# A change to a kernel

A Trainium2 kernel in raw Bass. Each change is traced through the code before it is run; then its result is given, and at the end why.

## The inputs

From the reference program:

~~~python
D_MODEL = 1024
BATCH = 1
SEQ = 256
DEPTH = 2
SSD_HEADS = 16
SSD_HEAD_DIM = 64
SSD_WIDTH = SSD_HEADS * SSD_HEAD_DIM
SSD_GROUPS = 4
SSD_STATE = 128
CONV_K = 4
SSD_CHUNK = 128
CONV_DIM = SSD_WIDTH + 2 * SSD_GROUPS * SSD_STATE
ATT_HEADS = 16
ATT_HEAD_DIM = 64
ATT_WIDTH = ATT_HEADS * ATT_HEAD_DIM
ATT_BRANCHES = ((128, 1), (512, 4), (2048, 16))
BAND_BLOCK = 128
MIX_WIDTH = SSD_WIDTH + ATT_WIDTH
IN_PROJ = SSD_WIDTH + CONV_DIM + SSD_HEADS + 3 * ATT_WIDTH
D_FF = 2816
EPS = 1e-6
DEPTH_2 = 1
CONV_DIM_2 = 512
CONV_WIDTH = 31
GLA_HEADS = 4
GLA_DK = 128
GLA_DV = 256
GLA_LOWRANK = 16
GLA_TAU = 16.0
GLA_CHUNK = 64
QK_DIM = GLA_HEADS * GLA_DK
V_DIM = GLA_HEADS * GLA_DV
N_BRANCH = 2
N_GROUPS = 4
EXPERTS_PER_GROUP = 8
N_EXPERTS = N_GROUPS * EXPERTS_PER_GROUP
TOP_K = 2
D_EXPERT = 512
N_MOD = 6
IN_SIZES = (2 * CONV_DIM_2, QK_DIM, QK_DIM, V_DIM, V_DIM, GLA_LOWRANK, N_BRANCH * D_MODEL)
_drawn_inputs = setup_inputs
def setup_inputs(seed=0):
    out = dict(first_inputs(seed))
    for name, value in second_inputs(seed + 1).items():
        if name != "x":
            out[name + "_2"] = value
    return out
def setup_inputs(seed=0):
    import zlib
    import numpy as np
    out = dict(_drawn_inputs(seed))
    spreads = {}
    factors = {'ffn1_norm': 3.5,
     'd_skip': 5.963,
     'ssd_norm': 3.205,
     'q_norm': 8.0,
     'k_norm': 8.0,
     'ffn2_norm': 5.293,
     'b_ada_2': 4.612,
     'g_norm1_2': 6.376,
     'b_dw_2': 64.0,
     'g_conv_ln_2': 64.0,
     'b_conv_ln_2': 200.0,
     'b_conv_pw_2': 157.92,
     'w_a2_2': 3.524,
     'b_a2_2': 34.582,
     'g_gla_norm_2': 8.0,
     'g_norm2_2': 5.044,
     'b_router_g_2': 22.965,
     'b_router_e_2': 80.078}
    for name, (base, spread) in spreads.items():
        noise = np.random.default_rng([zlib.crc32(name.encode()), seed]).standard_normal(out[name].shape)
        drawn = base * np.exp(spread * noise) if base else spread * noise
        out[name] = __import__('jax').numpy.asarray(drawn.astype(out[name].dtype))
    for name, factor in factors.items():
        out[name] = (out[name] * factor).astype(out[name].dtype)
    return out
~~~

## The kernel

This version passes the check below. Parts that the changes do not touch are left out, as marked.

~~~python
import itertools
from contextlib import ExitStack
import concourse.bass as bass
from concourse import mybir
import numpy as np
F32 = mybir.dt.float32
F32R = mybir.dt.float32r
U32 = mybir.dt.uint32
ALU = mybir.AluOpType
ACT = mybir.ActivationFunctionType
AX_X = mybir.AxisListType.X
P = 128
SEQ = 256
NT = SEQ // P
D = 1024
KD = D // P
# ... lines 17 to 24 left out
CONV_K = 4
XBC = 2048
NX = XBC // P
# ... lines 28 to 53 left out
CAP = 64
# ... lines 55 to 59 left out
K_ID, K_TRI, K_NEG, K_CNT, K_IOTA = 0, 128, 256, 640, 1024
N_CONST = 1088
def constants():
# ... lines 63 to 69 left out
    iota = np.broadcast_to(np.arange(CAP) + 1.0, (P, CAP))
# ... lines 71 to 97 left out
def two_blocks(nc, d, out):
# ... lines 99 to 122 left out
    fills += [(("pwa", 0), 1), (("pwb", 0), 1), (("pwa", 1), 1), (("pwb", 1), 1), ("ygla", 4), (("norm", U1 + 1), 4), ("router", 2),
              ("count", 1), ("moe", 7 + EXPERTS // 2 * 16)]
    slots += [("win2", N_PROJ2), ("pw", 2), ("glao", 4), ("wout2", 4), ("moe", EXPERTS * CPE)]
    rows_d += [("moe", EXPERTS * CPE)]
    BLOCKS = ("xbc", "z", "qk", "v", "qk2", "v2", "pc", "r", "gates", "ygla", "pwb")
    FILL, RING, ROWD = Order(fills), Order(slots), Order(rows_d)
    AF = attention_fills()
    ctx = ExitStack()
    with ctx:
        def sb(name, shape, dt=F32):
            return ctx.enter_context(nc.sbuf_tensor(name, shape, dt))
        def sem(name):
            return ctx.enter_context(nc.semaphore(name))
# ... lines 136 to 139 left out
        A_V2, A_PC, A_RT, A_OSQ = 6144, 8192, 10240, 26368
        rings = SLOTS * SLOT + SLOTS * SLOT_D
        with nc.sbuf_tensor("pad_v2", [P, rings + A_V2], F32), nc.sbuf_tensor("in_v2", [P, KD, SEQ], F32R) as in_v2, \
                nc.sbuf_tensor("in_pc", [P, KD, SEQ], F32R) as in_pc, \
                nc.sbuf_tensor("in_rT", [P, KD, SEQ], F32R) as in_rT, \
                nc.sbuf_tensor("pad_osq", [P, A_OSQ - A_RT - KD * SEQ], F32), \
# ... lines 146 to 149 left out
        low_at = [0]
        def beside(to):
            if to > low_at[0]:
                sb(f"pad{to}", [P, to - low_at[0]])
            low_at[0] = to
        def over(name, shape):
            low_at[0] += int(np.prod(shape))
            return sb(name, [P] + shape, F32R)
        A_HIGH = 2 * 2 * SEQ + NT * D
        A_HID = A_HIGH + NX * (SEQ + CONV_K - 1) + NX * SEQ + 3 * NT * D
        A_X = A_HIGH + NX * (SEQ + CONV_K - 1) + NX * SEQ + 4 * NT * D
        beside(2 * 2 * SEQ)
        ue = over("ue", [KD, 2, 2 * CAP])
        assert low_at[0] == A_HIGH
        high_b = over("high_b", [SLOTS, SLOT])
        high_r = over("high_r", [SLOTS, SLOT_D])
        A_OUT = low_at[0]
        beside(A_HID)
# ... lines 168 to 173 stand in the diff
        xnT = sb("xnT", [P, KD, SEQ])
        konst = sb("konst", [P, N_CONST])
        ones = sb("ones", [P, P])
# ... lines 177 to 191 left out
        at = [0]
        def part(shape):
            n = int(np.prod(shape))
            v = arena[:, at[0]:at[0] + n]
            at[0] += n
            if len(shape) == 2:
                v = v.rearrange("p (a b) -> p a b", a=shape[0])
            elif len(shape) == 3:
                v = v.rearrange("p (a b c) -> p a b c", a=shape[0], b=shape[1])
            return v
        stat = sb("stat", [P, 64])
        ss, std, rstd, half_rstd = stat[:, 0:2], stat[:, 2:4], stat[:, 4:6], stat[:, 6:8]
        gate_s = part([2, SEQ])
        hid = part([2, SEQ])
        xsc = part([NT, D])
        yatt = xsc
        here = at[0]
        xraw = part([NX, SEQ + CONV_K - 1])
        after = at[0]
        at[0] = here
        xtok = part([NT, D])
        xdt = part([NT, D])
        at[0] = max(after, at[0])
        here = at[0]
        xc = part([NX, SEQ])
        after = at[0]
        at[0] = here
        xdec = part([D])
        prev = part([GROUPS, BLK])
        at[0] = after
        z = part([NT, D])
# ... lines 223 to 244 left out
        at[0] = 2 * 2 * SEQ + NT * D
# ... lines 246 to 257 left out
        here = at[0]
        lev_e = part([2, GH * SEQ])
        lev_qk = part([2, GH * SEQ])
        at[0] = here
        merged = part([KD, SEQ])
        at[0] = here + 4 * GH * SEQ
# ... lines 264 to 266 left out
        assert at[0] == A_OSQ
# ... lines 268 to 272 left out
        assert at[0] <= ARENA, at[0]
# ... lines 274 to 276 left out
        u2h = ue[:, :, :, :].rearrange("p a b c -> p a (b c)")
# ... lines 278 to 287 left out
        shrow = lev_qk[:, 1, :]
        rows_d2 = nc.dram_tensor("rows_scratch", [PIECES * KD + 3 * KD, P], F32, kind="Internal").ap()
        at[0] = here + 4 * GH * SEQ + 2 * GH * P + GH * P + KD * SEQ
        y2 = part([NT, D])
        rowf = part([3, D])
        assert at[0] <= ARENA, at[0]
        at[0] = A_X + 2 * KD * SEQ
        routed = part([NT * D])
        rt = [0]
        def route(n, t=NT):
            rt[0] += t * n
            return routed[:, rt[0] - t * n:rt[0]].rearrange("p (t e) -> p t e", t=t)
        EP = EXPERTS + 2
# ... lines 301 to 312 stand in the diff
        selT = part([SEQ])
        assert at[0] <= A_HID
        gate_e = arena[:, 0:2 * SEQ]
# ... lines 316 to 318 left out
        lo_rows = xnT[:, :, :].rearrange("p a b -> p (a b)")[:, 0:D]
# ... lines 320 to 326 left out
        acc = ctx.enter_context(nc.psum_tensor("acc", [P, NT, D], F32))
# ... lines 328 to 340 left out
        filled = sem("filled")
        drained = [sem(f"drained{b}") for b in range(4)]
# ... lines 343 to 403 left out
        rows_out = sem("rows_out")
        garow_in = sem("garow_in")
# ... lines 406 to 411 stand in the diff
        mask_ready = sem("mask_ready")
        flag_ready = sem("flag_ready")
        sel_ready = sem("sel_ready")
        selw_ready = sem("selw_ready")
# ... lines 416 to 420 left out
        hid_high = sem("hid_high")
        hid_low = sem("hid_low")
# ... lines 423 to 429 stand in the diff
        dve_step = sem("dve_step")
        act_step = sem("act_step")
# ... lines 432 to 434 left out
        def wait_filled(eng, m):
            eng.wait_ge(filled, fill_count(m))
# ... lines 437 to 442 left out
        def bank_of(m):
            return misc[:, m % 4, :]
# ... lines 445 to 450 left out
        def expert_part(a, x):
            return a[:, (RING["moe"] + x) % SLOTS, :].rearrange("p (k f) -> p k f", k=KH)
        X_SPLIT = 4
        SPLIT = [(RING[k], uses) for k, uses in slots if k[0] == "ffn" or k == "moe"]
# ... lines 455 to 467 left out
        def pair_rows(half, c):
            return ring_d[:, (ROWD["moe"] + c) % SLOTS, :]
        def pair_freed(half, x):
            return freed[(RING["moe"] + x) % SLOTS]
        def pair_freed_d(half, c):
            return freed_d[(ROWD["moe"] + c) % SLOTS]
        def wait_pair(eng, half, i, x):
            n = RING["moe"] + 4 * half + x
# ... lines 476 to 491 left out
        M0 = FILL["moe"] + 7
        JOINED, OUT, TOKENS = (2, 11), (5, 14), (9, 10, 12, 13)
# ... lines 494 to 496 left out
        def wait_pair_drained(eng, i, j):
            eng.wait_ge(drained[(M0 + j) % 4], i * 4 + ((M0 + j) // 4 + 1))
        def wait_pair_filled(eng, i, k):
            eng.wait_ge(filled, i * FILLS + (FILLED0 + k))
# ... lines 501 to 511 left out
        def by_part(a):
            return a.rearrange("p (q k) -> p k q", k=KD)
        def token(t):
            return u2[:, t, :].rearrange("p (k q) -> p k q", k=KD)
        block = ctx.enter_context(nc.Block())
        @block.sync
        def _(sp):
# ... lines 519 to 603 left out
            def load_expert(e, x, w):
                claim(RING["moe"], e, x)
                sp.dma_start(expert_part(ring, x), w[bass.ds(e * D, D), :].rearrange("(p k) f -> p k f", p=P)
                             [:, x % 2 * KH:(x % 2 + 1) * KH, :]).then_inc(loaded[(RING["moe"] + x) % SLOTS], LOAD)
# ... lines 608 to 614 left out
        def _(pe):
# ... lines 616 to 627 left out
            def turn(m0, src, groups):
                for q in groups:
# ... lines 630 to 635 left out
                    mm.then_inc(filled, 1)
# ... lines 637 to 655 left out
            def gate_up(m0, n0, i, c, u=None):
# ... lines 657 to 667 left out
                mm.then_inc(filled, 1)
# ... lines 669 to 744 left out
            def ssd_and_projections(l, a):
# ... lines 746 to 767 left out
                mm.then_inc(filled, 1)
                project(l, FILL["z", l, 0], 0)
                pe.wait_ge(xc_ready, 4 * l + 2)
                for q in range(4):
# ... lines 772 to 775 left out
                    mm.then_inc(filled, 1)
# ... lines 777 to 780 left out
                mm.then_inc(filled, 1)
# ... lines 782 to 786 left out
                pe.matmul(b[:, 32:48], ones[:, :], adt[:, 0:HEADS], start=True, stop=True).then_inc(filled, 1)
                project(l, FILL["z", l, 3], 3)
                pe.wait_ge(xc_ready, 4 * (l + 1))
                for c in range(NT):
# ... lines 791 to 794 left out
                    mm.then_inc(filled, 1)
# ... lines 796 to 804 left out
                for s in range(8):
# ... lines 806 to 812 left out
                    mm.then_inc(filled, 1)
# ... lines 814 to 823 left out
                for q in range(2):
# ... lines 825 to 829 left out
                    mm.then_inc(filled, 1)
# ... lines 831 to 833 left out
                for q in range(2):
# ... lines 835 to 839 left out
                    mm.then_inc(filled, 1)
                project(l, FILL["v", l, 3], 15)
            def attention_and_out(l, a):
                m0 = FILL["att", l]
                n0 = RING["wout", l]
                def scores(h):
# ... lines 846 to 849 left out
                    pe.matmul(b[:, P:3 * P], q[:, P:SEQ], k, start=True, stop=True).then_inc(filled, 1)
                def turn_weights(h):
# ... lines 852 to 855 left out
                    mm.then_inc(filled, 1)
# ... lines 857 to 910 left out
            def modulation(p):
# ... lines 912 to 915 left out
                mm.then_inc(filled, 1)
            def w_in2():
# ... lines 918 to 921 left out
                mm.then_inc(filled, 1)
                for j in range(4):
                    cols_split(FILL["qk2", j], j)
                    if j == 0:
                        wait_drained(pe, FILL["a1"])
                        for q in range(2):
# ... lines 928 to 932 left out
                            mm.then_inc(filled, 1)
# ... lines 934 to 952 left out
            def pairs(k):
# ... lines 954 to 958 left out
                for t in range(NT):
# ... lines 960 to 968 left out
                    mm.then_inc(filled, 1)
            def cross():
# ... lines 971 to 976 left out
                mm.then_inc(filled, 1)
            def attended():
# ... lines 979 to 984 left out
                for h in range(GH):
# ... lines 986 to 993 left out
                    mm.then_inc(filled, 1)
            def squares():
                pe.wait_ge(o_sq, 1)
                for q in range(2):
# ... lines 998 to 1002 left out
                    mm.then_inc(filled, 1)
            def moment(k, name, src):
# ... lines 1005 to 1008 left out
                mm.then_inc(filled, 1)
            def conv_branch():
                pe.wait_ge(zs_ready, 1)
                for j in range(2):
# ... lines 1013 to 1015 left out
                    for q in range(2):
# ... lines 1017 to 1022 left out
                        mm.then_inc(freed[n % SLOTS] if q else filled, 1)
# ... lines 1024 to 1026 left out
            def turned_columns():
# ... lines 1028 to 1030 left out
                pe.transpose(b[0:3 * KD, P:2 * P], gains[:, :, :].rearrange("p a b -> p (a b)"), ident)\
                    .then_inc(filled, 1)
# ... lines 1033 to 1036 left out
                mm.then_inc(filled, 1)
            def w_out2():
# ... lines 1039 to 1053 left out
                for r in range(2):
                    n = RING["wout2"] + r
                    parts_in(r)
                    for kk in range(2):
                        for c in range(2):
                            mm = part_of(r, kk, c)
                    mm.then_inc(freed[n % SLOTS], 1)
                for c in range(2):
                    for r in range(2, 4):
# ... lines 1063 to 1065 left out
                        for kk in range(2):
                            mm = part_of(r, kk, c)
# ... lines 1068 to 1078 left out
            def router():
                banks = [claim_bank(FILL["router"] + t) for t in range(NT)]
                for k in range(KD):
                    if k % 2 == 0:
                        wait_drained(pe, FILL["norm", U1 + 1] + k // 2)
                    for t in range(NT):
                        mm = pe.matmul(banks[t][:, 0:N_GROUPS + EXPERTS], xnT[:, k, t * P:(t + 1) * P], wr[:, k, :],
                                       start=(k == 0), stop=(k == KD - 1))
                        if k == KD - 1:
                            mm.then_inc(filled, 1)
            def count():
# ... lines 1090 to 1095 left out
                pe.matmul(b[:, 2 * EXPERTS:3 * EXPERTS], ones[:, :], chosen[:, 1, :], start=False, stop=True)\
                    .then_inc(filled, 1)
            def gathered_experts():
                def claim3(i, j):
# ... lines 1100 to 1113 stand in the diff
                        for x in range(2 * g, 2 * g + 2):
                            wait_pair_split(pe, low_in, half, i, x)
                            for kk in range(KH):
                                k = x % 2 * KH + kk
                                pe.matmul(b, ue[:, k, half, :], expert_part(high_b, x)[:, kk, :], start=(k == 0),
                                          stop=False)
                                mm = pe.matmul(b, ue[:, k, half, :], expert_part(ring_low, x)[:, kk, :], start=False,
                                               stop=(k == KD - 1))
                            mm.then_inc(pair_freed(half, x), 1)
                def joined(i, half, j):
                    for q in range(2):
                        wait_pair_drained(pe, i, j + q)
                    b = claim3(i, JOINED[half])
                    for g in range(2):
                        for c in range(CPE):
                            at_ = (g * CPE + c) * CAP
                            mm = pe.matmul(b[:, at_:at_ + CAP], both[:, g, c * P:(c + 1) * P], join,
                                           start=True, stop=True)
                    mm.then_inc(filled, 1)
                def down_e(i, half, j):
                    banks = [claim3(i, j + c) for c in range(2)]
                    for c in range(CPE):
                        wait_pair_split_d(pe, low_in_d, half, i, c)
                        s = (ROWD["moe"] + c) % SLOTS
                        for cc in range(2):
                            cs = slice(cc * 512, (cc + 1) * 512)
                            pe.matmul(banks[cc], he[half][:, c, :], ring_d_low[:, s, cs], start=(c == 0), stop=False)
                            mm = pe.matmul(banks[cc], he[half][:, c, :], high_r[:, s, cs], start=False,
# ... lines 1142 to 1144 left out
                            elif c == CPE - 1:
                                mm.then_inc(filled, 1)
                def scatter(i, tokens=range(NT), last=False):
                    for j in (-2, -1):
                        wait_pair_drained(pe, i, j)
                    for t in tokens:
                        for c in range(2):
                            mm = pe.matmul(acc[:, t, c * 512:(c + 1) * 512], selT[:, t * P:(t + 1) * P],
                                           out_e[:, c * 512:(c + 1) * 512], start=False, stop=True,
                                           skip_group_check=True)
                        if last:
# ... lines 1156 to 1162 stand in the diff
                        wait_pair_drained(pe, i, j - 16)
                    gate_up_e(i, 0, 0)
                    scatter(i, [0])
                    joined(i, 0, 0)
                    scatter(i, [1])
                    pe.wait_ge(selw_ready, i + 1)
                    for t in range(NT):
                        pe.transpose(claim3(i, 3 + t)[:, 0:P], selw[:, t, :], ident).then_inc(filled, 1)
# ... lines 1171 to 1174 left out
                    gather(i, range(0, 2))
                    joined(i, 1, 7)
                    gather(i, range(2, 4))
# ... lines 1178 to 1180 left out
            def experts():
                m0 = FILL["moe"] + 4
                def gate_up8(i, c):
                    b = claim8(i, c)
                    half, turn_, cc = c // CPE % 2, i + c // 8, c % CPE
                    for g in range(2):
                        for x in range(2 * g, 2 * g + 2):
# ... lines 1188 to 1190 left out
                            for kk in range(KH):
                                k = x % 2 * KH + kk
                                mm = pe.matmul(b[:, g * SEQ:(g + 1) * SEQ], w[:, kk, cc * P:(cc + 1) * P],
# ... lines 1194 to 1196 left out
                    mm.then_inc(filled, 1)
# ... lines 1198 to 1225 left out
                for q in range(4):
                    wait_drained(pe, FILL["moe"] + q)
# ... lines 1228 to 1231 left out
            def params():
                pe.wait_ge(params_in, N_PARAMS * 16)
                for i, n in enumerate((N_COLA, N_COLA, P, N_COLC)):
                    b = claim_bank(FILL["params"] + i)
                    pe.transpose(b[:, 0:n], rows[0:n, i, :], ident[0:n, 0:n]).then_inc(filled, 1)
# ... lines 1237 to 1271 left out
        def _(pool):
            def load(p, k):
                w, col = (d["w_ada_2"][0], p * D) if p < 6 else (d["w_ada_f_2"], (p - 6) * D)
                pool.dma_start(w_ada[:, k % 2, :], w[k * P:(k + 1) * P, col:col + D]).then_inc(ada_in[k % 2], 16)
# ... lines 1276 to 1279 left out
            pool.dma_start(wdt[:, :, :, :].rearrange("p l k h -> p (l k) h"),
                          d["w_in"][:, :, D + XBC:D + XBC + HEADS].rearrange("l (k p) h -> p (l k) h", p=P)).then_inc(params_in, 16)
# ... lines 1282 to 1309 left out
            for p in range(PIECES):
                for k in range(KD):
# ... lines 1312 to 1314 left out
                    if k == 0:
                        if p:
                            pool.wait_ge(filled, fill_count(FILL["mod", p - 1]))
# ... lines 1318 to 1341 left out
            for t in range(NT):
                pool.tensor_tensor(token(t), by_part(x[:, t, :]), by_part(g1row), ALU.mult).then_inc(gained, 1)
# ... lines 1344 to 1347 left out
        def _(act):
# ... lines 1349 to 1375 left out
            def rms(u, after_it):
# ... lines 1377 to 1381 left out
                act.activation(row_rstd[:, :], acc[:, 0, 0:SEQ], ACT.Copy).then_inc(row_ready, 1)
            def high_block(n0, i, j):
                s = (n0 + j) % SLOTS
                act.wait_ge(loaded[s], i * LOAD + LOAD * ((n0 + j) // SLOTS + 1))
                act.activation(high_b[:, s, :], ring[:, s, :], ACT.Copy).then_inc(high_in[s], 1)
            def high_rows(d0, i, c):
                s = (d0 + c) % SLOTS
                act.wait_ge(loaded_d[s], i * LOAD + LOAD * ((d0 + c) // SLOTS + 1))
                act.activation(high_r[:, s, :], ring_d[:, s, :], ACT.Copy).then_inc(high_in_d[s], 1)
# ... lines 1391 to 1402 left out
            def gate(m0, i, j):
                act.wait_ge(filled, i * 4 + fill_count(m0 + j))
# ... lines 1405 to 1430 left out
            def ssd_and_projections(l):
# ... lines 1432 to 1436 left out
                act.activation(xh[:, :, :], xnT[:, :, :], ACT.Copy).then_inc(xs_high, 1)
                def high_w_block(b):
# ... lines 1439 to 1442 left out
                    act.activation(high_w(b), ring[:, n % SLOTS, :], ACT.Copy).then_inc(high_in[n % SLOTS], 1)
# ... lines 1444 to 1491 left out
                for j in range(4):
# ... lines 1493 to 1498 left out
                    if j == 1:
                        for q in range(2):
                            m = FILL["state", l] + q
                            wait_filled(act, m)
                            act.activation(prev[:, 2 * q:2 * q + 2, :], bank_of(m).rearrange("p (a b) -> p a b", a=2),
                                           ACT.Copy).then_inc(drained[m % 4], 1)
# ... lines 1505 to 1513 left out
            def attention(l):
                m0 = FILL["att", l]
                scale = HD ** -0.5
                def values_turned(q):
                    m = m0 + AF["Y", q]
                    wait_filled(act, m)
                    act.activation(yT[:, KD + 2 * q:KD + 2 * q + 2, :], bank_of(m).rearrange("p (a b) -> p a b", a=2),
                                   ACT.Copy).then_inc(drained[m % 4], 1)
                for h in range(HEADS + 2):
# ... lines 1523 to 1528 left out
                    if h >= 2:
# ... lines 1530 to 1534 left out
                        act.activation(pT[:, hh % 2, :], bank_of(m)[:, 0:3 * P], ACT.Copy).then_inc(pt_ready, 1)
# ... lines 1536 to 1545 left out
            def w_in2():
                m, n0 = FILL["a1"], RING["win2"]
                wait_filled(act, m)
                act.activation(a1T[0:RANK, :], bank_of(m)[0:RANK, 0:SEQ], ACT.Copy).then_inc(drained[m % 4], 1)
# ... lines 1550 to 1566 left out
                act.activation(u2h, xnT[:, :, :], ACT.Copy).then_inc(u2_high, 1)
# ... lines 1568 to 1596 left out
                for h in range(GH):
                    m = FILL["o"] + h
                    wait_filled(act, m)
                    act.activation(oT[:, 2 * h:2 * h + 2, :], bank_of(m).rearrange("p (a b) -> p a b", a=2),
                                   ACT.Copy).then_inc(drained[m % 4], 1)
# ... lines 1602 to 1624 left out
                act.activation(u2h, oT, ACT.Copy).then_inc(u2_high, 1)
                for b in range(17, 25):
                    high(b)
            def gathered_experts():
                def high(i, half, x):
                    n = RING["moe"] + 4 * half + x
                    s = n % SLOTS
                    wait_pair(act, half, i, x)
                    act.activation(high_b[:, s, :], ring[:, s, :], ACT.Copy).then_inc(high_in[s], 1)
                def high_d(i, half, c):
                    s = (ROWD["moe"] + c) % SLOTS
                    wait_pair_d(act, half, i, c)
                    act.activation(high_r[:, s, :], ring_d[:, s, :], ACT.Copy).then_inc(high_in_d[s], 1)
                def copy3(i, j, dst, src):
                    act.activation(dst, src, ACT.Copy).then_inc(drained[(M0 + j) % 4], 1)
                def gate3(i, half):
                    wait_pair_filled(act, i, F_JOINED[half])
                    act.activation(gate_e[:, half * BLK:(half + 1) * BLK], bank_of(M0 + JOINED[half])[:, 0:BLK],
                                   ACT.Silu).then_inc(gate_ready, 1)
                def products(i, half, j):
                    for g in range(2):
                        wait_pair_read(act, half, i, 2 * g + 1)
                        copy3(i, j + g, both[:, g, :], bank_of(M0 + j + g))
                def outs3(i, half):
                    rows_, other = (slice(h * CAP, (h + 1) * CAP) for h in (half, 1 - half))
                    for c in range(2):
# ... lines 1651 to 1654 left out
                        j = OUT[half] + c
                        act.activation(lo_rows[rows_, c * 512:(c + 1) * 512], bank_of(M0 + j)[other, :], ACT.Copy)\
                            .then_inc(lo_ready, 1)
# ... lines 1658 to 1666 stand in the diff
                    if part_:
                        for c in range(CPE):
                            high_d(i, 0, c)
                        products(i, 0, 0)
                def until_down(i):
                    high(i, 1, 0)
                    gate3(i, 0)
                    high(i, 1, 1)
                    for t in range(NT):
                        wait_pair_filled(act, i, F_CHOICE[t])
                        copy3(i, 3 + t, selT[:, t * P:(t + 1) * P], bank_of(M0 + 3 + t)[:, 0:P])
                    for x in range(2, 4):
                        high(i, 1, x)
                def from_down(i, last):
                    act.activation(stat[:, 60:62], konst[:, K_CNT:K_CNT + 2], ACT.Silu)
                    outs3(i, 0)
# ... lines 1683 to 1693 stand in the diff
                    outs3(i, 1)
                    if not last:
                        high(i + 1, 0, 3)
# ... lines 1697 to 1699 left out
                tokens(0, range(4), -1)
# ... lines 1701 to 1708 left out
            def experts():
                m0 = FILL["moe"] + 4
                for q in range(4):
                    wait_filled(act, FILL["moe"] + q)
                    act.activation(xnT[:, 2 * q:2 * q + 2, :], bank_of(FILL["moe"] + q)
                                   .rearrange("p (a b) -> p a b", a=2), ACT.Copy)\
                        .then_inc(drained[(FILL["moe"] + q) % 4], 1)
# ... lines 1716 to 1722 left out
            for l in range(DEPTH):
# ... lines 1724 to 1729 left out
                if not l:
                    for i, dst in enumerate((cola[:, 0, :], cola[:, 1, :], colb[:, :], colc[:, :])):
                        m = FILL["params"] + i
                        wait_filled(act, m)
                        act.activation(dst, bank_of(m)[:, 0:dst.shape[1]], ACT.Copy).then_inc(drained[m % 4], 1)
# ... lines 1735 to 1749 left out
            act.activation(modt[0:PIECES * KD, 0:P], bank_of(m)[0:PIECES * KD, 0:P], ACT.Copy)
            act.activation(modt[0:3 * KD, P:2 * P], bank_of(m)[0:3 * KD, P:2 * P], ACT.Copy)\
# ... lines 1752 to 1756 left out
            turned(FILL["norm", U1 + 1], range(4), xnT, 0, lambda k: gains[:, 1, k:k + 1])
            act.wait_ge(var_ready, U1 + 2)
            act.activation(std, ss, ACT.Sqrt).then_inc(std_ready, 1)
# ... lines 1760 to 1765 stand in the diff
                if x_ == 1:
                    act.wait_ge(rt_in, 1)
                    act.activation(rt_ge, rt_gd, ACT.Exp)
# ... lines 1769 to 1783 left out
        def _(dve):
# ... lines 1785 to 1791 left out
            def link(ins):
                after_step(step(ins))
            def turned(m0, groups, dst, first, gain, shift=None):
                for q in groups:
                    wait_filled(dve, m0 + q)
                    b = bank_of(m0 + q)
                    for kk in range(2):
                        k = 2 * q + kk
                        src = b[:, kk * SEQ:(kk + 1) * SEQ]
# ... lines 1801 to 1805 left out
            def rms(u):
# ... lines 1807 to 1810 left out
                dve.tensor_scalar(ss, ss, 1.0 / D, EPS, ALU.mult, ALU.add).then_inc(var_ready, 1)
                dve.wait_ge(std_ready, u + 1)
                link(dve.reciprocal(rstd, std))
# ... lines 1814 to 1859 left out
            def ffn(f, u):
# ... lines 1861 to 1864 left out
                def chunk(i, j, more_):
                    dve.wait_ge(filled, i * 4 + fill_count(m0 + j))
# ... lines 1867 to 1900 left out
            def ssd_and_projections(l):
                n0 = RING["win", l]
                rms(3 * l + 1)
                def low_w_block(b):
                    n = n0 + 8 + b
                    wait_split(dve, high_in, n)
                    dve.tensor_tensor(ring_low[:, n % SLOTS, :], ring[:, n % SLOTS, :],
                                      high_w(b).bitcast(F32), ALU.subtract).then_inc(low_in[n % SLOTS], 1)
# ... lines 1909 to 2022 left out
                def squares(part_, t):
                    if t == 0:
                        for j in range(4):
                            wait_drained(dve, FILL["qk", l, 4 * part_ + j])
# ... lines 2027 to 2303 left out
            def merge():
# ... lines 2305 to 2319 left out
                for q in range(4):
# ... lines 2321 to 2329 left out
                    dve.tensor_tensor(merged_l[:, ks, :], merged[:, ks, :], merged_h[:, ks, :].bitcast(F32),
                                      ALU.subtract).then_inc(merged_ready, 1)
# ... lines 2332 to 2335 left out
                dve.tensor_tensor(join, ident[:, 0:CAP], ident[:, CAP:P], ALU.add).then_inc(zero_ready, 1)
# ... lines 2337 to 2354 left out
            def routing():
                n36 = N_GROUPS + EXPERTS
                for t in range(NT):
                    m = FILL["router"] + t
                    wait_filled(dve, m)
                    dve.scalar_tensor_tensor(out=logit[:, t, :], in0=bank_of(m)[:, 0:n36], scalar=rstd[:, t:t + 1],
# ... lines 2361 to 2364 left out
                def first_max(score, width, top, mark):
                    link(dve.tensor_reduce(top, score, AX_X, ALU.max))
                    link(dve.tensor_tensor(mark, score, top.to_broadcast([P, NT, width]), ALU.is_equal))
                    link(dve.tensor_tensor(mark, mark, rank[:, 0:width].unsqueeze(1).to_broadcast([P, NT, width]),
                                           ALU.mult))
                    link(dve.tensor_reduce(rt_r, mark, AX_X, ALU.max))
                    link(dve.tensor_tensor(mark, mark, rt_r.to_broadcast([P, NT, width]), ALU.is_equal))
                first_max(lg, N_GROUPS, rt_mg, rt_og)
                link(dve.tensor_scalar(rt_pen, rt_og, -NEG, NEG, ALU.mult, ALU.add))
                for t in range(NT):
                    s = step(dve.tensor_tensor(
                        cand[:, t, :].rearrange("p (g e) -> p g e", g=N_GROUPS),
                        le[:, t, :].rearrange("p (g e) -> p g e", g=N_GROUPS),
                        rt_pen[:, t, :].unsqueeze(2).to_broadcast([P, N_GROUPS, PER_GROUP]), ALU.add))
# ... lines 2379 to 2384 left out
                dve.tensor_tensor(rt_gd, lg, rt_mg.to_broadcast([P, NT, N_GROUPS]), ALU.subtract)
                dve.tensor_tensor(rt_pd, rt_m2, rt_m1, ALU.subtract).then_inc(rt_in, 1)
            def weighing():
# ... lines 2388 to 2391 left out
                cv = comb[:, :, 0:EXPERTS]
                for t in range(NT):
                    link(dve.scalar_tensor_tensor(out=cv[:, t, :], in0=mark2[:, t, :], scalar=rt_pe[:, t, :],
                                                  in1=mark1[:, t, :], op0=ALU.mult, op1=ALU.add))
# ... lines 2396 to 2403 stand in the diff
                b = bank_of(m)
                link(dve.tensor_reduce(number[:, 0, :], b[:, 2 * EXPERTS:3 * EXPERTS], AX_X, ALU.max))
                dve.tensor_scalar(flag[:, :], number[:, 0, :], CAP + 0.5, None, ALU.is_lt).then_inc(flag_ready, 1)
# ... lines 2407 to 2409 left out
            def gathered_experts():
                g0 = 2 * DEPTH * NF
                iota = konst[:, K_IOTA:K_IOTA + CAP]
                def both_of(a, e):
                    two = a[:, :, e:e + 2] if isinstance(e, int) else a[:, :, bass.ds(e, 2)]
                    return two.unsqueeze(3).to_broadcast([P, NT, 2, CAP])
# ... lines 2416 to 2426 stand in the diff
                    dve.tensor_tensor(ring_low[:, s, :], ring[:, s, :], high_b[:, s, :].bitcast(F32), ALU.subtract)\
                        .then_inc(low_in[s], 1)
                def low_d(i, half, c):
                    wait_pair_split_d(dve, high_in_d, half, i, c)
                    s = (ROWD["moe"] + c) % SLOTS
                    dve.tensor_tensor(ring_d_low[:, s, :], ring_d[:, s, :], high_r[:, s, :].bitcast(F32),
                                      ALU.subtract).then_inc(low_in_d[s], 1)
                def hidden_e(i, half):
                    j = JOINED[half]
                    hs = slice(half * CAP, (half + 1) * CAP)
# ... lines 2437 to 2439 left out
                    dve.tensor_tensor(hid_e[:, :, hs], by_chunk(bank_of(M0 + j)[:, BLK:2 * BLK]),
                                      by_chunk(gate_e[:, half * BLK:(half + 1) * BLK]), ALU.mult)\
                        .then_inc(drained[(M0 + j) % 4], 1)
                    wait_pair_drained(dve, i, j)
                    ls = slice((1 - half) * CAP, (2 - half) * CAP)
                    dve.tensor_copy(he[half][:, :, hs], hid_e[:, :, hs]).then_inc(hid_high, 1)
                    dve.wait_ge(hid_high, i * 2 + (g0 + half + 1))
                    dve.tensor_tensor(he[half][:, :, ls], hid_e[:, :, hs], he[half][:, :, hs].bitcast(F32),
                                      ALU.subtract).then_inc(hid_low, 1)
                def outs(i, half):
                    rows_ = slice(half * CAP, (half + 1) * CAP)
                    for c in range(2):
                        cs = slice(c * 512, (c + 1) * 512)
                        dve.wait_ge(lo_ready, i * 4 + (2 * half + c + 1))
# ... lines 2454 to 2467 stand in the diff
                    if outs_of is not None:
                        outs(outs_of, 1)
                    for c in range(CPE):
                        low_d(i, 0, c)
                def pair(i, last):
# ... lines 2473 to 2480 left out
                    for x in range(2, 4):
                        low(i, 1, x)
# ... lines 2483 to 2503 stand in the diff
                first_weights(0)
                with dve.Fori(0, EXPERTS // 2 - 1) as i:
                    pair(i, False)
                pair(EXPERTS // 2 - 1, True)
                for t in range(NT):
                    dve.wait_ge(scattered, t + 1)
                    for c in range(2):
                        cs = slice(c * 512, (c + 1) * 512)
                        ins = dve.tensor_tensor(y2[:, t, cs], acc[:, t, cs], rowf[:, 0, cs], ALU.mult)
                    ins.then_inc(y_ready, 1)
            def experts():
                m0, g0 = FILL["moe"] + 4, 2 * DEPTH * NF
# ... lines 2516 to 2523 left out
                def add_expert(i, half):
                    dve.wait_ge(acc_free, i * 2 + (A1 + 1 + half))
                    wait_pair_summed(dve, half, i, CPE - 1)
                    for t in range(NT):
                        for c in range(2):
                            cs = slice(c * 512, (c + 1) * 512)
                            e = i * 2 + half
                            w = comb[:, t, e:e + 1] if isinstance(e, int) else comb[:, t, bass.ds(e, 1)]
                            ins = dve.scalar_tensor_tensor(out=y2[:, t, cs], in0=acc[:, t, cs], scalar=w,
                                                           in1=y2[:, t, cs], op0=ALU.mult, op1=ALU.add)
# ... lines 2534 to 2539 stand in the diff
                    hidden8(0, c)
                with dve.Fori(0, EXPERTS // 2 - 1) as i:
# ... lines 2542 to 2553 left out
                for t in range(NT):
                    dve.tensor_tensor(y2[:, t, :], y2[:, t, :], rowf[:, 0, :], ALU.mult).then_inc(y_ready, 1)
            def final():
                for t in range(NT):
                    dve.wait_ge(y_ready, t + 1)
                    link(dve.tensor_tensor(x[:, t, :], x[:, t, :], y2[:, t, :], ALU.add))
                    link(dve.tensor_tensor_reduce(xsc[:, t, :], x[:, t, :], x[:, t, :], 1.0, 0.0,
                                                  ALU.mult, ALU.add, ss[:, t:t + 1]))
                    dve.tensor_scalar(ss[:, t:t + 1], ss[:, t:t + 1], 1.0 / D, EPS, ALU.mult, ALU.add)\
                        .then_inc(var_ready, 1)
                for t in range(NT):
                    dve.wait_ge(std_ready, U1 + 3 + t)
                    link(dve.reciprocal(rstd[:, t:t + 1], std[:, t:t + 1]))
                    link(dve.scalar_tensor_tensor(out=xsc[:, t, :], in0=x[:, t, :], scalar=rstd[:, t:t + 1],
# ... lines 2568 to 2649 left out
~~~

## The check

Each version is built for the chip and then run in the instruction-level simulator with its race detector on. The run must end, and the outputs must be finite and agree with the reference within bounds. A version can fail by a data race, a semaphore race, a deadlock, NaN or inf, wrong values, a read of memory that it has not written, or a refusal by the build. The simulator fills memory that was never written with NaN and refuses most reads of bytes that still belong to an earlier tile.

## Change 1, to the kernel above

~~~diff
--- before.py
+++ after.py
@@ -168,6 +168,9 @@
         hidh, hidl = over("hidh", [2, SEQ]), over("hidl", [2, SEQ])
         beside(A_X)
         xh, xl = over("xh", [KD, SEQ]), over("xl", [KD, SEQ])
+        beside(A_X + 2 * KD * SEQ + NT * D)
+        sel = over("sel", [NT, 2 * CAP])
+        A_JOIN = low_at[0]
         beside(ARENA)
         x = sb("x", [P, NT, D])
         x_rows = x[:, :, :]
@@ -301,12 +304,14 @@
         comb, place = route(EP), route(EP)
         logit = route(N_GROUPS + EXPERTS)
         number = route(1)
-        at[0] = A_X
-        u2 = part([NT, D])
-        sel = part([NT, 2 * CAP])
+        at[0] = A_JOIN
+        join = part([CAP])
+        assert at[0] <= A_OSQ
+        u2 = y2
+        uh, ul = (a[:, :, :].rearrange("p a b -> p (a b)").rearrange("p (t d) -> p t d", t=NT) for a in (xh, xl))
+        at[0] = A_HID + 4 * SEQ
         both = part([2, 2 * BLK])
-        join = part([CAP])
-        assert at[0] <= A_X + 2 * KD * SEQ
+        assert at[0] <= A_X
         at[0] = A_OUT
         out_e = part([D])
         selw = part([NT, 2 * CAP])
@@ -406,6 +411,9 @@
         rows_in = sem("rows_in")
         gained = sem("gained")
         zeroed = sem("zeroed")
+        u2_rows = sem("u2_rows")
+        uh_ready = sem("uh_ready")
+        ul_ready = sem("ul_ready")
         rt_in = sem("rt_in")
         rt_exp = sem("rt_exp")
         y_final = sem("y_final")
@@ -423,7 +431,6 @@
         xs_high = sem("xs_high")
         xs_low = sem("xs_low")
         xh_ready = sem("xh_ready")
-        ue_high = sem("ue_high")
         y_ready = sem("y_ready")
         scattered = sem("scattered")
         lo_ready = sem("lo_ready")
@@ -1100,14 +1107,22 @@
                     wait_pair_drained(pe, i, j - 4)
                     return bank_of(M0 + j)
                 def gather(i, groups, before=0):
-                    for q in groups:
-                        b = claim3(i, TOKENS[q] - before)
-                        for kk in range(2):
-                            k = 2 * q + kk
-                            for t in range(NT):
-                                mm = pe.matmul(b[:, kk * P:(kk + 1) * P], u2[:, t, k * P:(k + 1) * P], sel[:, t, :],
-                                               start=(t == 0), stop=(t == NT - 1))
-                        mm.then_inc(filled, 1)
+                    banks = {}
+                    for part_, rows_ in enumerate((uh, ul)):
+                        if before and part_ and groups[0] == 0:
+                            pe.wait_ge(ul_ready, NT)
+                        for q in groups:
+                            if not part_:
+                                banks[q] = claim3(i, TOKENS[q] - before)
+                            b = banks[q].rearrange("p (k h s c) -> p k s h c", k=2, h=2, s=2)
+                            for kk in range(2):
+                                k = 2 * q + kk
+                                for t in range(NT):
+                                    mm = pe.matmul(b[:, kk, part_], rows_[:, t, k * P:(k + 1) * P],
+                                                   sel[:, t, :].rearrange("p (h c) -> p h c", h=2),
+                                                   start=(t == 0), stop=(t == NT - 1))
+                            if part_:
+                                mm.then_inc(filled, 1)
                 def gate_up_e(i, half, j):
                     for g in range(2):
                         b = claim3(i, j + g)
@@ -1156,7 +1171,8 @@
                             mm.then_inc(scattered, 1)
                 g0 = 2 * DEPTH * NF
                 pe.wait_ge(sel_ready, 1)
-                gather(0, range(4), 16)
+                gather(0, range(0, 2), 16)
+                gather(0, range(2, 4), 16)
                 pe.wait_ge(zero_ready, 1)
                 with pe.Fori(0, EXPERTS // 2) as i:
                     for j in TOKENS:
@@ -1658,9 +1674,8 @@
                 def tokens(i, groups, turn_=0):
                     for q in groups:
                         wait_pair_filled(act, i, F_TOKENS[q] if turn_ == 0 else q - 3)
-                        act.activation(ue[:, 2 * q:2 * q + 2, :, 0:CAP],
-                                       bank_of(M0 + TOKENS[q])[:, 0:2 * P].rearrange("p (a b c) -> p a b c", a=2, b=2),
-                                       ACT.Copy).then_inc(ue_high, 1)
+                        act.activation(ue[:, 2 * q:2 * q + 2, :, :].rearrange("p a b c -> p (a b c)"),
+                                       bank_of(M0 + TOKENS[q]), ACT.Copy).then_inc(drained[(M0 + TOKENS[q]) % 4], 1)
                 def first_weights(i, part_):
                     for x in ((0,), (2, 3))[part_]:
                         high(i, 0, x)
@@ -1683,11 +1698,11 @@
                     for c in range(CPE):
                         high_d(i, 1, c)
                     products(i, 1, 7)
+                    tokens(i, (0, 1))
+                    gate3(i, 1)
                     if not last:
                         high(i + 1, 0, 0)
-                    tokens(i, range(2))
-                    gate3(i, 1)
-                    tokens(i, range(2, 4))
+                    tokens(i, (2, 3))
                     if not last:
                         for x in range(1, 3):
                             high(i + 1, 0, x)
@@ -1760,6 +1775,10 @@
             act.activation(stat[:, 58:60], konst[:, K_CNT:K_CNT + 2], ACT.Exp)
             wait_slot_read(act, RING["wout2"] + 3)
             for x_ in range(4):
+                if x_ == 2:
+                    for t in range(NT):
+                        act.wait_ge(u2_rows, t + 1)
+                        act.activation(uh[:, t, :], u2[:, t, :], ACT.Copy).then_inc(uh_ready, 1)
                 n = RING["moe"] + x_
                 act.wait_ge(loaded[n % SLOTS], LOAD * (n // SLOTS + 1))
                 act.activation(high_b[:, n % SLOTS, :], ring[:, n % SLOTS, :], ACT.Copy).then_inc(high_in[n % SLOTS], 1)
@@ -2396,8 +2415,8 @@
                     link(dve.tensor_scalar(cv[:, t, :], cv[:, t, :], rt_m[:, t, :], None, ALU.mult))
             def token_rows(t):
                 dve.wait_ge(gained, t + 1)
-                link(dve.scalar_tensor_tensor(out=token(t), in0=token(t), scalar=rstd[:, t:t + 1],
-                                              in1=by_part(shrow), op0=ALU.mult, op1=ALU.add))
+                dve.scalar_tensor_tensor(out=token(t), in0=token(t), scalar=rstd[:, t:t + 1],
+                                         in1=by_part(shrow), op0=ALU.mult, op1=ALU.add).then_inc(u2_rows, 1)
             def placing():
                 m = FILL["count"]
                 wait_filled(dve, m)
@@ -2416,11 +2435,11 @@
                 def by_half(a):
                     return a.rearrange("p t (h c) -> p t h c", h=2)
                 def choose(e):
-                    dve.tensor_tensor(by_half(sel), iota.unsqueeze(1).unsqueeze(1).to_broadcast([P, NT, 2, CAP]),
+                    dve.tensor_tensor(by_half(sel[:, :, :]), iota.unsqueeze(1).unsqueeze(1).to_broadcast([P, NT, 2, CAP]),
                                       both_of(place, e), ALU.is_equal).then_inc(sel_ready, 1)
                 def weigh(e, i):
                     dve.wait_ge(sel_ready, i + 1)
-                    dve.tensor_tensor(by_half(selw), by_half(sel), both_of(comb, e), ALU.mult).then_inc(selw_ready, 1)
+                    dve.tensor_tensor(by_half(selw), by_half(sel[:, :, :].bitcast(F32)), both_of(comb, e), ALU.mult).then_inc(selw_ready, 1)
                 def low(i, half, x):
                     wait_pair_split(dve, high_in, half, i, x)
                     s = (RING["moe"] + x) % SLOTS
@@ -2454,14 +2473,6 @@
                         j = OUT[half] + c
                         dve.tensor_tensor(out_e[rows_, cs], bank_of(M0 + j)[rows_, :], lo_rows[rows_, cs], ALU.add)\
                             .then_inc(drained[(M0 + j) % 4], 1)
-                def tokens(i, groups):
-                    for q in groups:
-                        dve.wait_ge(ue_high, i * 4 + (4 + q + 1))
-                        j = TOKENS[q]
-                        dve.tensor_tensor(ue[:, 2 * q:2 * q + 2, :, CAP:2 * CAP],
-                                          bank_of(M0 + j)[:, 0:2 * P].rearrange("p (a b c) -> p a b c", a=2, b=2),
-                                          ue[:, 2 * q:2 * q + 2, :, 0:CAP].bitcast(F32), ALU.subtract)\
-                            .then_inc(drained[(M0 + j) % 4], 1)
                 def first_weights(i, outs_of=None):
                     for x in range(1, 4):
                         low(i, 0, x)
@@ -2483,21 +2494,21 @@
                     outs(i, 0)
                     for c in range(CPE):
                         low_d(i, 1, c)
-                    tokens(i, range(2))
                     hidden_e(i, 1)
                     if not last:
                         low(i + 1, 0, 0)
-                    tokens(i, range(2, 4))
                     if last:
                         outs(i, 1)
                     else:
                         first_weights(i + 1, i)
                 choose(0)
+                for t in range(NT):
+                    dve.wait_ge(uh_ready, t + 1)
+                    dve.tensor_tensor(ul[:, t, :], u2[:, t, :], uh[:, t, :].bitcast(F32), ALU.subtract)\
+                        .then_inc(ul_ready, 1)
                 weighing()
                 weigh(0, 0)
-                tokens(-1, range(1))
                 low(0, 0, 0)
-                tokens(-1, range(1, 4))
                 for j in (-5, -2, -1):
                     wait_pair_drained(dve, 0, j - 4)
                     dve.nop().then_inc(drained[(M0 + j) % 4], 1)
@@ -2534,6 +2545,8 @@
                     return ins
                 weighing()
                 dve.nop().then_inc(sel_ready, 1)
+                dve.wait_ge(uh_ready, NT)
+                wait_filled(dve, FILL["moe"] + 3)
                 dve.memset(y2.rearrange("p a b -> p (a b)"), 0.0).then_inc(zero_ready, 1)
                 dve.wait_ge(zero_ready, 2)
                 for c in range(CPE):
~~~

### Trace

1. The hunks, in order.
- Allocation: `sel` becomes an F32R tensor `[NT, 2 * CAP]` after a pad, and `A_JOIN` follows it.
- Views: `join` moves to `A_JOIN`, `u2` becomes `y2`, `uh, ul` are views of `xh, xl`, and `both` moves to `A_HID + 4 * SEQ`.
- Semaphores: `u2_rows`, `uh_ready` and `ul_ready` are added; `ue_high` goes.
- PE `gather`: two passes (`uh`, then `ul`) into 64-column pieces of each bank, with one wait on `ul_ready`.
- PE start: the initial gather is split into groups 0..1 and 2..3.
- ACT `tokens`: copies the whole bank to `ue` and increments `drained`.
- ACT `from_down`: tokens (0,1) and `gate3` move ahead of `high(i + 1, 0, 0)`.
- ACT before the experts: at `x_ == 2` it waits on `u2_rows` and writes `uh`.
- DVE: `token_rows` increments `u2_rows`; `choose` and `weigh` use the new `sel`; `tokens` is removed; `ul` is formed after `choose(0)`; the dense path gains two waits before `memset(y2)`.

2. Space. A_HIGH = 1024 + 2048 = 3072. A_HID = 3072 + 4144 + 4096 + 6144 = 17456 and A_X = 19504. `xh` is 19504..21552 and `xl` is 21552..23600. `routed` is 23600..25648, `sel` 25648..25904 and `join` 25904..25968, under A_OSQ = 26368. `both` is 18480..19504, ending exactly at A_X, and `hidh`/`hidl` end at 18480. Both asserts hold, and the new views are disjoint from one another. Earlier tenants of those words, and of `y2`, are partly in lines left out.

3. Is the new matmul legal and correctly shaped? `uh`/`ul` and `sel` are all F32R. The bank's 512 words are viewed as k=2, h=2, s=2, c=64. `b[:, kk, part_]` is `[P, 2, 64]` with stride 128 between halves, and `sel[:, t, :]` viewed as (h c) gives the same `[2, 64]`. The flat order k, h, s, c matches `ue[k, half, 0:64]` high and `ue[k, half, 64:128]` low, so ACT's flat 512-word copy lands correctly.

4. Could `start=(t == 0)` destroy an earlier piece? The PSUM page of the Trainium skill says the first matmul of a group clears the written bits of the whole bank, not its data. Each (kk, part) group runs t=0 then t=1 before the next starts, and the columns are disjoint. A later start clears bits of a finished piece that is not added to again. Values stand: `sel` has at most one 1 per column, so a piece is a selected row of `uh` or of `ul`.

5. Banks. TOKENS are 9, 10, 12, 13, which modulo 4 (relative to M0) are 1, 2, 0, 1. In the initial gather, fills -7 and -6 are claimed, both passes run, and `filled` rises twice. Only then is fill -3 (bank 1 again) claimed, which waits for ACT to drain -7. ACT's q=0 copy needs only the first group's `filled`. The split prevents a cycle. In-loop groups are already pairs: 9 and 10, then 12 and 13.

6. `filled` still rises once per q in the order q0..q3, because the increment sits in the second pass. `drained` for these fills now comes from ACT. Could it mix with DVE's nops? The nop for -2 on bank 2 waits for the drain of -6, and the nop for -1 on bank 3 waits for -5. Each fill is claimed after the previous drain of its bank, so the increments are ordered.

7. The removed `ue_high` and DVE `tokens`: no printed wait on `ue_high` remains. Readers of `ue` rely on `for j in TOKENS: wait_pair_drained(pe, i, j - 16)`, and one ACT instruction now writes both halves before that increment. For overwriting `ue`, ACT's `products(i, 1, 7)` first waits for reads of x = 1 and x = 3, the last `gate_up_e` reads of half 1. Ordered.

8. ACT reordering: `gate3(i, 1)` needs PE's `joined(i, 1, 7)`, which follows gather of 0..1 and ACT's products. Fill 13 needs drain 9, which ACT gives in `tokens(i, (0, 1))` before it waits for q=2, 3. No cycle appears.

9. `u2` to `uh` to `ul`. DVE `token_rows(t)` increments `u2_rows`. ACT waits `u2_rows >= t + 1`, copies `uh[:, t, :]`, and increments `uh_ready`. DVE waits `uh_ready >= t + 1`, then writes `ul` and increments `ul_ready`. DVE's read of `u2` is covered through ACT's wait, so the removed `link` does no harm there.

10. Now the PE side of the first trip. PE executes `pe.wait_ge(sel_ready, 1)`, then `gather(0, range(0, 2), 16)`. With part_ = 0 the condition `if before and part_ and groups[0] == 0` is false, so no wait is taken. PE claims -7 and issues matmuls with `rows_ = uh`. With part_ = 1 it waits `ul_ready >= 2`, which does imply `uh`, but four groups (two q, two kk) over `uh` have been issued by then.

11. Does `sel_ready >= 1` imply `uh` is written? It is incremented by `choose(0)`, the first DVE instruction of `gathered_experts`. DVE's `dve.wait_ge(uh_ready, t + 1)` stands after `choose(0)`. `choose` reads `place` and `iota`, neither made by the `uh` copies. Before it, `placing` waits for the count fill from PE.

12. Could the bank claims imply it? Claim -7 waits for drain -11, and -6 for drain -10. Given the fill list, -8 is count, -9 and -10 are the router, and -11 is the last norm fill. The norm columns are turned by ACT before its Sqrt, ahead of the `x_` loop; the router fills are read by DVE in `routing`. None follows the `uh` copy at `x_ == 2`.

13. Could another ACT signal do it? `uh_ready` is new, so every use of it is in the diff: ACT's increment, and DVE's waits in the two expert paths. PE has none. An ACT increment later than the copy, such as `high_in` for x = 2, is waited on for weights after the gather; part of PE's entry to the branch is left out, but the printed chain to the gather passes through none. The DVE wait for the Exp results belongs to `weighing`, after `choose(0)`, and that Exp precedes the copy anyway.

14. So ACT's write of `uh` (19504..21552) and PE's first-pass read are unordered. The overview page of the Trainium skill says engines run in parallel and synchronise only through semaphores. ACT may still be waiting at `loaded` for x = 0 or 1 while DVE passes `choose(0)`. The stale words were used earlier as part of the arena, so NaN is less likely to be what is met first.

15. Remaining places. The second group (2..3) follows the `ul_ready` wait on the same queue and is ordered. In-loop gathers are too. The dense path's memset waits for `uh_ready` and the fourth fill, covering both readers of `u2`.

16. Weighing: layout, banks, counts and legality close. The open fault is the first pass over `uh` with no wait reaching `uh_ready`; a race detector should meet it at the first gather. Residual doubt is a hidden wait in the left-out branch entry. The forecast is a data race on `uh` between ACT and PE.

Verdict before the run: it fails with a data race (chance of passing: 13 in 100).

### Result

The version failed with a data race.

~~~text
RaceCondition: Single-core race (core 0)
READ(xh) without proper synchronization with prior op WRITE(xh) which is Activation instruction #719, but this READ is only synchronized with Activation instructions through #713.
Prior Instruction I-10078 : ACT Activation wait:S[u2_rows]>=1 out=[dt.float32r@xh_set:[[2048, 128], [1, 1024]]] in=[dt.float32@arena_set+26368:[[32512, 128], [1, 1024]], 0, 1, 0] func=ActivationFunctionType.Copy  update:S[uh_ready]++1
Current Instruction I-7654 :  PE Matmult wait:S[drained3]>=95 out=[dt.float32@misc_set+1536:[[2048, 128], [128, 2], [1, 64]]] in=[dt.float32r@sel_set:[[256, 128], [1, 128]], dt.float32r@xh_set:[[2048, 128], [1, 128]]] start_tensor_calc=True stop_tensor_calc=False tile_size=(128, 128) tile_position=(0, 0) 
~~~

## Trying a fix

Steps 10 to 14 found this fault. Activation #719 waits `u2_rows` >= 1 and writes `xh`, viewed as `uh`; the PE Matmult, waiting only on `drained3` >= 95, reads `xh` with PE synchronised through #713. A PE wait on `uh_ready` must precede the first pass.

~~~diff
--- before.py
+++ after.py
@@ -1110,6 +1110,6 @@
                     banks = {}
                     for part_, rows_ in enumerate((uh, ul)):
-                        if before and part_ and groups[0] == 0:
-                            pe.wait_ge(ul_ready, NT)
+                        if before and groups[0] == 0:
+                            pe.wait_ge((uh_ready, ul_ready)[part_], NT)
                         for q in groups:
                             if not part_:
~~~

PE now waits `uh_ready` >= 2 before the first `uh` matmul and still waits `ul_ready` >= 2 before `ul`. Both counts end at NT = 2, and PE's later gathers follow in its queue. ACT's copies depend on `u2_rows` and earlier loads, not on this gather, so no cycle is printed, and the `ul_ready` wait already required them. The risk is a second fault hidden behind the first, in arena reuse around `sel`, `join`, `both` or `y2`. Chance of passing: 77 in 100.

The patched version passed the check.

The run confirms that the `uh_ready` wait removes the race and that no second fault shows in this check; the patched version was not run on a chip. It cures the fault. The first t = 0 product needs only the t = 0 copy, so waiting for `NT` copies there orders a little more than it must. "must precede" is too strong: `choose(0)` could instead follow DVE's `uh_ready` waits.

## Why change 1 failed

The overview page of the Trainium skill gives the rule: engines synchronise only through semaphores. Before the change PE read `u2` itself, written by DVE in `token_rows`. DVE's `link` and its later `sel_ready` increment likely covered that read, though the call order is left out. Making ACT the operand's last writer voided the cover. A chip would be exposed too, since PE could multiply stale words; this was not run.

The trace in hindsight. Steps 10 to 13 decided it, and they hold. The sums in step 2 recount to 19504, 23600, 25648, 25904 and 25968.

The pass of the patched version settles, for the simulator, the doubts over the five-axis bank view, the starts within one bank, ACT's full-bank drain and the reordered ACT queue. Step 13's remark on PE's entry to the branch, step 12's drain of the router fills and step 15's dense path rested partly on left-out lines. Step 14's remark on NaN was a guess.

To carry over. When a change gives a matmul operand a new last writer on another engine, check that each consumer, including the first pass before a loop, is ordered after that write, for example by a wait on the writer's own semaphore, or on one that another engine increments only after it has itself waited for the write.
